# Stage A scheduling rework: activation loads and scaling moved to the Act engine, RMS statistics split from the load loop, norm-tile loads prefetched

A Trainium2 kernel in raw Bass for eight cores, reviewed for correctness before it was run.

## The reference

~~~python
import math
import jax, jax.numpy as jnp
from jax import lax
import numpy as np
D_MODEL = 4096
BATCH = 4
SEQ = 4096
DEPTH = 1
CHUNK = 64
N_META = 16
Q_BLOCK = 128
NEG_INF = -1e30
RMS_EPS = 1e-6
MIX_WIDTH = D_MODEL
DIFF_WIDTH = MIX_WIDTH // 2
MLA_WIDTH = MIX_WIDTH - DIFF_WIDTH
DIFF_HEAD_DIM = 128
DIFF_V_DIM = 2 * DIFF_HEAD_DIM
DIFF_HEADS = DIFF_WIDTH // DIFF_V_DIM
DIFF_QK_WIDTH = DIFF_HEADS * 2 * DIFF_HEAD_DIM
MLA_NOPE = 128
MLA_ROPE = 64
MLA_V_DIM = 128
MLA_HEADS = MLA_WIDTH // MLA_V_DIM
Q_LORA = 1536
KV_LORA = 512
ROPE_THETA = 10000.0
IN_SIZES = (DIFF_QK_WIDTH, DIFF_QK_WIDTH, DIFF_WIDTH, DIFF_WIDTH,
            Q_LORA, KV_LORA, MLA_ROPE, MLA_WIDTH)
IN_WIDTH = sum(IN_SIZES)
kernel_name = 'hybrid_diffattn_mla_meta_chunk_causal'
def _rms_norm(x, g):
    xf = x.astype(jnp.float32)
    y = xf * lax.rsqrt(jnp.mean(xf * xf, axis=-1, keepdims=True) + RMS_EPS)
    return (y * g.astype(jnp.float32)).astype(x.dtype)
def _rope(x, cos, sin):
    half = x.shape[-1] // 2
    x1, x2 = x[..., :half], x[..., half:]
    c = cos.astype(x.dtype)
    s = sin.astype(x.dtype)
    return jnp.concatenate([x1 * c - x2 * s, x1 * s + x2 * c], axis=-1)
def _alibi_slopes(n_heads):
    return 2.0 ** (-8.0 * jnp.arange(1, n_heads + 1, dtype=jnp.float32) / n_heads)
def _chunk_id(pos):
    return jnp.where(pos < N_META, 0, (pos - N_META) // CHUNK + 1)
def _chunk_causal_mask(q_pos, k_pos):
    return _chunk_id(k_pos)[None, :] <= _chunk_id(q_pos)[:, None]
def _sweep(attend, q_arrays, pos):
    meta_out = attend(tuple(q[:, :N_META] for q in q_arrays), pos[:N_META], N_META)
    total = pos.shape[0]
    n_blk = (total - N_META) // Q_BLOCK
    def to_blocks(q):
        r = q[:, N_META:]
        r = r.reshape((r.shape[0], n_blk, Q_BLOCK) + r.shape[2:])
        return jnp.moveaxis(r, 1, 0)
    blocks = tuple(to_blocks(q) for q in q_arrays)
    pos_blocks = pos[N_META:].reshape(n_blk, Q_BLOCK)
    out = lax.map(lambda xs: attend(xs[:-1], xs[-1], total), blocks + (pos_blocks,))
    out = jnp.moveaxis(out, 0, 1)
    out = out.reshape((out.shape[0], n_blk * Q_BLOCK) + out.shape[3:])
    return jnp.concatenate([meta_out, out], axis=1)
def _diff_attention(q, k, v, lam, pos, slopes):
    scale = DIFF_HEAD_DIM ** -0.5
    def attend(qb, q_pos, n_keys):
        (qb,) = qb
        kb = k[:, :n_keys]
        vb = v[:, :n_keys]
        k_pos = pos[:n_keys]
        dist = jnp.abs(q_pos[:, None] - k_pos[None, :]).astype(jnp.float32)
        bias = -slopes[:, None, None] * dist[None]
        s = jnp.einsum('bqhmd,bkhmd->bmhqk', qb, kb,
                       preferred_element_type=jnp.float32) * scale + bias
        s = jnp.where(_chunk_causal_mask(q_pos, k_pos), s, NEG_INF)
        p = jax.nn.softmax(s, axis=-1)
        w = p[:, 0] - lam * p[:, 1]
        return jnp.einsum('bhqk,bkhe->bqhe', w.astype(vb.dtype), vb)
    return _sweep(attend, (q,), pos)
def _mla_attention(q_nope, q_rope, k_nope, k_rope, v, pos):
    scale = (MLA_NOPE + MLA_ROPE) ** -0.5
    def attend(qb, q_pos, n_keys):
        qn, qr = qb
        k_pos = pos[:n_keys]
        s = (jnp.einsum('bqhd,bkhd->bhqk', qn, k_nope[:, :n_keys], preferred_element_type=jnp.float32)
             + jnp.einsum('bqhr,bkr->bhqk', qr, k_rope[:, :n_keys], preferred_element_type=jnp.float32)) * scale
        s = jnp.where(_chunk_causal_mask(q_pos, k_pos), s, NEG_INF)
        p = jax.nn.softmax(s, axis=-1)
        vb = v[:, :n_keys]
        return jnp.einsum('bhqk,bkhe->bqhe', p.astype(vb.dtype), vb)
    return _sweep(attend, (q_nope, q_rope), pos)
def _hybrid_layer(h, pos, cos, sin, slopes, lambda_init, norm_pre, w_in,
                  lq1, lk1, lq2, lk2, subln, g_cq, g_ckv, w_uq, w_ukv, w_out, norm_post):
    b, l, _ = h.shape
    u = _rms_norm(h, norm_pre)
    z = jnp.einsum('bld,de->ble', u, w_in)
    points = []
    acc = 0
    for size in IN_SIZES[:-1]:
        acc += size
        points.append(acc)
    dq, dk, dv, dg, cq, ckv, kr, mg = jnp.split(z, points, axis=-1)
    dq = dq.reshape(b, l, DIFF_HEADS, 2, DIFF_HEAD_DIM)
    dk = dk.reshape(b, l, DIFF_HEADS, 2, DIFF_HEAD_DIM)
    dv = dv.reshape(b, l, DIFF_HEADS, DIFF_V_DIM)
    f32 = jnp.float32
    lam = (jnp.exp(jnp.sum(lq1.astype(f32) * lk1.astype(f32)))
           - jnp.exp(jnp.sum(lq2.astype(f32) * lk2.astype(f32))) + lambda_init)
    oa = _diff_attention(dq, dk, dv, lam, pos, slopes)
    oa = _rms_norm(oa, subln) * (1.0 - lambda_init)
    out_a = oa.reshape(b, l, DIFF_WIDTH) * jax.nn.silu(dg)
    cq = _rms_norm(cq, g_cq)
    q = jnp.einsum('blr,re->ble', cq, w_uq).reshape(b, l, MLA_HEADS, MLA_NOPE + MLA_ROPE)
    q_nope, q_rope = q[..., :MLA_NOPE], q[..., MLA_NOPE:]
    q_rope = _rope(q_rope, cos[:, None, :], sin[:, None, :])
    ckv = _rms_norm(ckv, g_ckv)
    kv = jnp.einsum('blr,re->ble', ckv, w_ukv).reshape(b, l, MLA_HEADS, MLA_NOPE + MLA_V_DIM)
    k_nope, v = kv[..., :MLA_NOPE], kv[..., MLA_NOPE:]
    k_rope = _rope(kr, cos, sin)
    ob = _mla_attention(q_nope, q_rope, k_nope, k_rope, v, pos)
    out_b = ob.reshape(b, l, MLA_WIDTH) * jax.nn.silu(mg)
    mix = jnp.concatenate([out_a, out_b], axis=-1)
    y = jnp.einsum('ble,ed->bld', mix, w_out)
    return h + _rms_norm(y, norm_post)
def setup_inputs(seed: int = 0) -> dict:
    key = jax.random.key(seed)
    ks = jax.random.split(key, 16)
    f32 = jnp.float32
    nrm = lambda k, shape, s: jax.random.normal(k, shape, f32) * s
    gain = lambda k, shape: 1.0 + 0.02 * jax.random.normal(k, shape, f32)
    return {
        'x': nrm(ks[0], (BATCH, SEQ, D_MODEL), 1.0),
        'meta_tokens': nrm(ks[1], (N_META, D_MODEL), 1.0),
        'norm_pre': gain(ks[2], (DEPTH, D_MODEL)),
        'w_in': nrm(ks[3], (DEPTH, D_MODEL, IN_WIDTH), D_MODEL ** -0.5),
        'diff_lambda_q1': nrm(ks[4], (DEPTH, DIFF_HEAD_DIM), 0.1),
        'diff_lambda_k1': nrm(ks[5], (DEPTH, DIFF_HEAD_DIM), 0.1),
        'diff_lambda_q2': nrm(ks[6], (DEPTH, DIFF_HEAD_DIM), 0.1),
        'diff_lambda_k2': nrm(ks[7], (DEPTH, DIFF_HEAD_DIM), 0.1),
        'diff_subln': gain(ks[8], (DEPTH, DIFF_V_DIM)),
        'mla_norm_q': gain(ks[9], (DEPTH, Q_LORA)),
        'mla_norm_kv': gain(ks[10], (DEPTH, KV_LORA)),
        'w_uq': nrm(ks[11], (DEPTH, Q_LORA, MLA_HEADS * (MLA_NOPE + MLA_ROPE)), Q_LORA ** -0.5),
        'w_ukv': nrm(ks[12], (DEPTH, KV_LORA, MLA_HEADS * (MLA_NOPE + MLA_V_DIM)), KV_LORA ** -0.5),
        'w_out': nrm(ks[13], (DEPTH, MIX_WIDTH, D_MODEL), MIX_WIDTH ** -0.5),
        'norm_post': gain(ks[14], (DEPTH, D_MODEL)),
    }
def reference(x, meta_tokens, norm_pre, w_in, diff_lambda_q1, diff_lambda_k1, diff_lambda_q2,
              diff_lambda_k2, diff_subln, mla_norm_q, mla_norm_kv, w_uq, w_ukv, w_out, norm_post):
    b = x.shape[0]
    meta = jnp.broadcast_to(meta_tokens[None].astype(x.dtype), (b, N_META, x.shape[-1]))
    h = jnp.concatenate([meta, x], axis=1)
    total = h.shape[1]
    pos = jnp.arange(total, dtype=jnp.int32)
    inv_freq = 1.0 / (ROPE_THETA ** (jnp.arange(0, MLA_ROPE, 2, dtype=jnp.float32) / MLA_ROPE))
    ang = pos.astype(jnp.float32)[:, None] * inv_freq[None, :]
    cos, sin = jnp.cos(ang), jnp.sin(ang)
    slopes = _alibi_slopes(DIFF_HEADS)
    for layer in range(DEPTH):
        lambda_init = 0.8 - 0.6 * math.exp(-0.3 * layer)
        h = _hybrid_layer(h, pos, cos, sin, slopes, lambda_init, norm_pre[layer], w_in[layer],
                          diff_lambda_q1[layer], diff_lambda_k1[layer], diff_lambda_q2[layer],
                          diff_lambda_k2[layer], diff_subln[layer], mla_norm_q[layer],
                          mla_norm_kv[layer], w_uq[layer], w_ukv[layer], w_out[layer], norm_post[layer])
    return h[:, N_META:]
~~~

## The kernel before

This version passed the check below.

Parts that the change does not touch are left out, as marked.

~~~python
from contextlib import ExitStack
import numpy as np
import concourse.bass as bass
import concourse.mybir as mybir
from concourse.bass_utils import run_bass_kernel_spmd
F32 = mybir.dt.float32
BF16 = mybir.dt.bfloat16
AF = mybir.ActivationFunctionType
ALU = mybir.AluOpType
AX = mybir.AxisListType
ENGS = ['pe', 'act', 'dve', 'pool', 'sp']
SEM_CAP = 12000
DEBUG = False
class T:
    __slots__ = ('name', 'w', 'r')
    def __init__(self, name=''):
        self.name = name
        self.w = None
        self.r = []
class Op:
    __slots__ = ('eng', 'fn', 'raw', 'oth', 'dma', 'key', 'sig', 'sem', 'val', 'name')
class Prog:
# ... lines 23 to 90 left out
    def emit(self, stack):
# ... lines 92 to 100 left out
        def newsem(tag):
            nsem[0] += 1
            return stack.enter_context(nc.semaphore(f"s{nsem[0]}_{tag}"))
# ... lines 104 to 182 left out
D = 4096
KC = 32
NTOK = 4112
NOWN = 2048
INW = 12352
C_DQ, C_DK, C_DV, C_DG, C_CQ, C_CKV, C_KR, C_MG = 0, 2048, 4096, 6144, 8192, 9728, 10240, 10304
EPS = 1e-6
NEG = -30000.0
ARENA_BYTES = 207 * 1024
SLAB_COLS = [c0 + 256 * i for c0, n in ((C_DQ, 8), (C_DK, 8), (C_DV, 8), (C_DG, 8), (C_CQ, 6), (C_CKV, 2), (C_MG, 8)) for i in range(n)]
SLAB_OF = {c0: i for i, c0 in enumerate(SLAB_COLS)}
def _blocks(par):
    return [8 * j + 2 * i + o for j in range(4) for o in (1 - par, par) for i in range(4)]
def build_nc():
    nc = bass.Bass("TRN2", target_bir_lowering=False)
    dk = "ExternalOutput" if DEBUG else "Internal"
    def din(name, shape, dt=F32):
        return nc.dram_tensor(name, list(shape), dt, kind="ExternalInput").ap()
    def dscr(name, shape, dt):
        return nc.dram_tensor(name, list(shape), dt, kind=dk).ap()
# ... lines 203 to 223 left out
    out_d = nc.dram_tensor("out", [NOWN, D], F32, kind="ExternalOutput").ap()
    QD = dscr("QD", [16, 128, NOWN], BF16)
    KD = dscr("KD", [16, 128, NTOK], BF16)
    VD = dscr("VD", [NTOK, 2048], BF16)
    GD = dscr("GD", [NOWN, 2048], F32)
    QN = dscr("QN", [16, 128, NOWN], BF16)
    QR = dscr("QR", [8, 128, NOWN], BF16)
    KN = dscr("KN", [16, 128, NTOK], BF16)
    KR = dscr("KR", [128, NTOK], BF16)
    VM = dscr("VM", [NTOK, 2048], BF16)
    GM = dscr("GM", [NOWN, 2048], F32)
    MIX = dscr("MIX", [32, 128, NOWN], BF16)
    YS = dscr("YS", [NOWN, D], F32)
    CK = dscr("CK", [4, 128, NTOK], BF16)
    CQ = dscr("CQ", [12, 128, NOWN], BF16)
    UT = dscr("UT", [4, 128, 32, 512], BF16)
    RP = dscr("RP", [4, 512], F32)
    WOB = nc.dram_tensor("WOB", [8, 128, 16384], BF16, kind="Internal").ap()
    stack = ExitStack()
    with stack:
        arena_t = stack.enter_context(nc.sbuf_tensor("arena", [128, ARENA_BYTES // 4], F32))
        ps_t = stack.enter_context(nc.psum_tensor("ps", [128, 4096], F32))
        P = Prog(nc)
        bank = [ps_t[:, i * 512:(i + 1) * 512] for i in range(8)]
        Tb = [T(f"bank{i}") for i in range(8)]
        dram_T = {}
        def DT(*key):
            t = dram_T.get(key)
            if t is None:
                t = T(str(key))
                dram_T[key] = t
            return t
        A = Arena(arena_t[:], ARENA_BYTES)
# ... lines 257 to 259 left out
        onesf = A.alloc([128], F32)
        gpre = A.alloc([32], F32)
        gcq = A.alloc([12], F32)
        gckv = A.alloc([4], F32)
        gsubB = A.alloc([256], F32)
        lams = A.alloc([8], F32)
        Tc = T("consts")
        Tlam = T("lam")
        const_base = A.off
        ci = [0]
        def cload(dst, src):
            ci[0] += 1
            P.add('sp', lambda e: e.dma_start(out=dst, in_=src), writes=[Tc], dma=1, key=f'c{ci[0]}')
        cload(identf, ident_d)
        cload(gpre, gpre_d)
        cload(gcq, gcq_d)
        cload(gckv, gckv_d)
        cload(gsubB, gsub_d.partition_broadcast(128))
        P.add('dve', lambda e: e.tensor_copy(out=identb, in_=identf), reads=[Tc], writes=[Tc])
        P.add('dve', lambda e: e.memset(onesb, 1.0), writes=[Tc])
        P.add('dve', lambda e: e.memset(onesf, 1.0), writes=[Tc])
        P.add('dve', lambda e: e.tensor_scalar_mul(out=gsubB, in0=gsubB, scalar1=0.8), reads=[Tc], writes=[Tc])
        neglam = lams[:, 5:6]
        stage_a(nc, P, A, bank, Tb, DT, dict(
            xT=xT, xTm=xTm, w_in=w_in, w_kr=w_kr, w_uq=w_uq, w_ukv=w_ukv, KD=KD, VD=VD, GD=GD, QD=QD, QN=QN, QR=QR, KN=KN, KR=KR, VM=VM, GM=GM,
            CK=CK, CQ=CQ, UT=UT, RP=RP, onesb=onesb, onesf=onesf, identf=identf, gpre=gpre, gcq=gcq, gckv=gckv, gsubB=gsubB, Tc=Tc,
            lams=lams, Tlam=Tlam, lam4_d=lam4_d, cosk_d=cosk_d, sink_d=sink_d, cosq_d=cosq_d, sinq_d=sinq_d))
        P.barrier()
        if STAGES >= 2:
            stage_b(nc, P, A, const_base, bank, Tb, dict(ps=ps_t[:],
                identb=identb, onesb=onesb, Tc=Tc, neglam=neglam, Tlam=Tlam,
                abias_d=abias_d, b2d_d=b2d_d,
                QD=QD, KD=KD, VD=VD, GD=GD, QN=QN, QR=QR, KN=KN, KR=KR, VM=VM, GM=GM, MIX=MIX, w_out=w_out, WOB=WOB))
            P.barrier()
        if STAGES >= 3:
            stage_c(nc, P, A, const_base, bank, Tb, dict(MIX=MIX, YS=YS, w_out=w_out, xo=xo, gpost_d=gpost_d, out_d=out_d, WOB=WOB))
        else:
            A.off = const_base
            z = A.alloc([4096], F32)
# ... lines 299 to 301 left out
            for i in range(16):
                P.add('sp', lambda e, i=i: e.dma_start(out=out_d[i * 128:(i + 1) * 128, :], in_=z), reads=[Tz], writes=[To], dma=1, key='oz')
            P.barrier()
        P.emit(stack)
        print("semaphores used:", P.nsem, "ops:", {e: len(P.ops[e]) for e in ENGS})
    return nc
STAGES = 3
def stage_a(nc, P, A, bank, Tb, DT, c):
    xT, xTm, w_in, w_kr, w_uq, w_ukv = c['xT'], c['xTm'], c['w_in'], c['w_kr'], c['w_uq'], c['w_ukv']
    KD, VD, GD, QD, QN, QR, KN, KR, VM, GM = (c[k] for k in ['KD', 'VD', 'GD', 'QD', 'QN', 'QR', 'KN', 'KR', 'VM', 'GM'])
    CK, CQ, UT, RP = c['CK'], c['CQ'], c['UT'], c['RP']
    onesb, onesf, identf, gpre, gcq, gckv, gsubB, Tc = (c[k] for k in ['onesb', 'onesf', 'identf', 'gpre', 'gcq', 'gckv', 'gsubB', 'Tc'])
    uT = A.alloc([4, 32, 512], BF16, 'uT')
    TuT = [[T() for _ in range(32)] for _ in range(4)]
    uTm = A.alloc([32, 16], BF16)
    TuTm = T()
    slab_raw = [A.alloc([8192], BF16, 'slab') for _ in range(3)]
    Tslab = [T() for _ in range(3)]
    Rpre = A.alloc([2064], F32)
    TRp = [T() for _ in range(5)]
    rtok = A.alloc([33], F32)
    Trt = [[T() for _ in range(5)] for _ in range(2)]
    xfp = [(A.alloc([512], F32), T()) for _ in range(6)]
    fp = Rot(xfp[0:3])
    acc = A.alloc([512], F32)
    Tacc = T()
# ... lines 328 to 330 left out
    SSB = 7
    sqb = [None]
    def lam_of():
# ... lines 334 to 338 left out
        for i in range(4):
            P.add('sp', lambda e, i=i: e.dma_start(out=lt4[:, i, :], in_=c['lam4_d'][i:i + 1, :].partition_broadcast(128)), writes=[Tlt], dma=1, key=f'lam{i}')
        P.add('dve', lambda e: e.memset(lams, 0.0), writes=[Tlam])
        for i in range(2):
            P.add('dve', lambda e, i=i: e.tensor_mul(out=lw4[:, i, :], in0=lt4[:, 2 * i, :], in1=lt4[:, 2 * i + 1, :]), reads=[Tlt], writes=[Tlw])
            P.add('dve', lambda e, i=i: e.reduce_sum(out=lams[:, i:i + 1], in_=lw4[:, i, :], axis=AX.X), reads=[Tlw], writes=[Tlam])
            P.add('act', lambda e, i=i: e.activation(out=lams[:, 2 + i:3 + i], in_=lams[:, i:i + 1], func=AF.Exp), reads=[Tlam], writes=[Tlam])
        P.add('dve', lambda e: e.tensor_sub(out=lams[:, 4:5], in0=lams[:, 3:4], in1=lams[:, 2:3]), reads=[Tlam], writes=[Tlam])
        P.add('dve', lambda e: e.tensor_scalar_add(out=lams[:, 5:6], in0=lams[:, 4:5], scalar1=-0.2), reads=[Tlam], writes=[Tlam])
    def store(dst, src, srcT, dstTs):
        P.add('sp', lambda e: e.dma_start(out=dst, in_=src), reads=[srcT], writes=dstTs, dma=1, key=('st', id(srcT)))
    def rsqrt(dst, src, inv, rT, wT):
        P.add('dve', lambda e: e.tensor_scalar(out=dst, in0=src, scalar1=inv, scalar2=EPS, op0=ALU.mult, op1=ALU.add), reads=rT, writes=[wT])
        P.add('act', lambda e: e.activation(out=dst, in_=dst, func=AF.Sqrt), reads=[wT], writes=[wT])
        P.add('dve', lambda e: e.reciprocal(out=dst, in_=dst), reads=[wT], writes=[wT])
    def rtok_of(phase, t, nblk, n, row, Trow):
        b = mmb.next()
        for i in range(nblk):
            nt = min(128, n)
            P.add('pe', lambda e, i=i, nt=nt: e.matmul(bank[b][0:nt, i:i + 1], lhsT=row[:, 128 * i:128 * i + nt], rhs=identf[:, 0:1], start=True, stop=True),
                  reads=[Trow, Tc], writes=[Tb[b]])
        c0 = 16 * phase + 4 * t if t < 4 else 32
        nt = min(128, n)
        P.add('dve', lambda e: e.tensor_copy(out=rtok[0:nt, c0:c0 + nblk], in_=bank[b][0:nt, 0:nblk]), reads=[Tb[b]], writes=[Trt[phase][t]])
    def prep(phase, t, bufs, lead):
        mt = 2 * t + phase
        xr = Rot(bufs)
        held = []
        def load(k):
            xa, Txa = xr.next()
            P.add('sp', lambda e: e.dma_start(out=xa, in_=xT[mt][:, k, :]), writes=[Txa], dma=1, key=('x', id(Txa)))
            held.append((xa, Txa))
        for k in range(lead):
            load(k)
        for k in range(32):
            if k + lead < 32:
                load(k + lead)
            xa, Txa = held.pop(0)
            if phase == 0:
                P.add('dve', lambda e, xa=xa, k=k: e.tensor_scalar_mul(out=uT[:, t, k, :], in0=xa, scalar1=gpre[:, k:k + 1]), reads=[Txa, Tc], writes=[TuT[t][k]])
            else:
                sb, Tsb = stb.next()
                P.add('dve', lambda e, xa=xa, sb=sb, k=k: e.tensor_scalar_mul(out=sb, in0=xa, scalar1=gpre[:, k:k + 1]), reads=[Txa, Tc], writes=[Tsb])
                store(UT[t][:, k, :], sb, Tsb, [DT('UT', t, k)])
            if k == 0:
                P.add('act', lambda e, xa=xa: e.activation(out=acc, in_=xa, func=AF.Square), reads=[Txa], writes=[Tacc])
            else:
                P.add('act', lambda e, xa=xa: e.activation(out=xa, in_=xa, func=AF.Square), reads=[Txa], writes=[Txa])
                P.add('dve', lambda e, xa=xa: e.tensor_tensor(out=acc, in0=acc, in1=xa, op=ALU.add), reads=[Txa, Tacc], writes=[Tacc])
            yield
        yield
        P.add('pe', lambda e: e.matmul(bank[SSB], lhsT=onesf, rhs=acc, start=True, stop=True), reads=[Tacc, Tc], writes=[Tb[SSB]])
        yield
        if phase == 0:
            row, Trow = Rpre[:, 512 * t:512 * t + 512], TRp[t]
        else:
            row, Trow = acc, Tacc
        rsqrt(row, bank[SSB], 1.0 / D, [Tb[SSB]], Trow)
        yield
        yield
        rtok_of(phase, t, 4, 512, row, Trow)
        if phase == 1:
            P.add('sp', lambda e: e.dma_start(out=RP[t:t + 1, :], in_=row[0:1, :]), reads=[Trow], writes=[DT('RP', t)], dma=1, key='rp')
        yield
    def prep_meta():
        xa, Txa = fp.next()
        x3 = xa.rearrange("p (k t) -> p k t", k=32)
        P.add('sp', lambda e: e.dma_start(out=x3, in_=xTm), writes=[Txa], dma=1, key=('x', id(Txa)))
        P.add('dve', lambda e: e.tensor_tensor(out=uTm, in0=x3, in1=gpre.unsqueeze(2).to_broadcast([128, 32, 16]), op=ALU.mult), reads=[Txa, Tc], writes=[TuTm])
        P.add('act', lambda e: e.activation(out=xa, in_=xa, func=AF.Square), reads=[Txa], writes=[Txa])
        yield
        P.add('dve', lambda e: e.reduce_sum(out=Rpre[:, 2048:2064], in_=xa.rearrange("p (k t) -> p t k", k=32), axis=AX.X), reads=[Txa], writes=[TRp[4]])
        P.add('pe', lambda e: e.matmul(bank[SSB][:, 0:16], lhsT=onesf, rhs=Rpre[:, 2048:2064], start=True, stop=True), reads=[TRp[4], Tc], writes=[Tb[SSB]])
        rsqrt(Rpre[:, 2048:2064], bank[SSB][:, 0:16], 1.0 / D, [Tb[SSB]], TRp[4])
        yield
        rtok_of(0, 4, 1, 16, Rpre[:, 2048:2064], TRp[4])
        yield
    bg = [None]
    def tick():
        if bg[0] is not None:
            if next(bg[0], 'end') == 'end':
                bg[0] = None
    phase_ = [0]
    ticks_at = {15}
    def tile_of(t):
        ph = phase_[0]
        if t == 4:
            return dict(n=16, u=lambda k: uTm[:, k, :], Tu=lambda k: TuTm, R=Rpre[:, 2048:2064], TR=TRp[4], g0=0, rc=32, blks=[(0, 16)], Trt=Trt[0][4])
        return dict(n=512, u=lambda k: uT[:, t, k, :], Tu=lambda k: TuT[t][k], R=Rpre[:, 512 * t:512 * t + 512], TR=TRp[t], g0=16 + 1024 * t + 512 * ph, own0=512 * t,
                    rc=16 * ph + 4 * t, blks=[(128 * i, 128) for i in range(4)], Trt=Trt[ph][t])
    def mm_fm(ti, wv, Tw, col):
        b = mmb.next()
        n = ti['n']
        for k in range(32):
            P.add('pe', lambda e, k=k: e.matmul(bank[b][:, 0:n], lhsT=wv[:, k, col:col + 128], rhs=ti['u'](k), start=(k == 0), stop=(k == 31)),
                  reads=[Tw, ti['Tu'](k)], writes=[Tb[b]])
            if k in ticks_at:
                tick()
        return b
    def evac_scaled(b, ti, dst, dTs):
        n = ti['n']
        sb, Tsb = stb.next()
        P.add('dve', lambda e: e.tensor_tensor(out=sb[:, 0:n], in0=bank[b][:, 0:n], in1=ti['R'], op=ALU.mult), reads=[Tb[b], ti['TR']], writes=[Tsb])
        store(dst, sb[:, 0:n], Tsb, dTs)
    def job_fm(dst_fn):
        def run(t, buf, Tw):
            ti = tile_of(t)
            wv = buf.rearrange("p (k n) -> p k n", k=32)
            for blk in range(2):
                b = mm_fm(ti, wv, Tw, 128 * blk)
                dst, dTs = dst_fn(blk, ti)
                evac_scaled(b, ti, dst, dTs)
                tick()
        return run
    def job_kr(t, buf, Tw):
        ti = tile_of(t)
        n, g0 = ti['n'], ti['g0']
        wv = buf[:, 0:4096].rearrange("p (k n) -> p k n", k=32)
        b = mm_fm(ti, wv, Tw, 0)
        ck, Tck = fp.next()
        sk, Tsk = fp.next()
        P.add('sp', lambda e: e.dma_start(out=ck[:, 0:n], in_=c['cosk_d'][:, g0:g0 + n]), writes=[Tck], dma=1, key=('x', id(Tck)))
        P.add('sp', lambda e: e.dma_start(out=sk[:, 0:n], in_=c['sink_d'][:, g0:g0 + n]), writes=[Tsk], dma=1, key=('x', id(Tsk)))
        P.add('dve', lambda e: e.tensor_tensor(out=ck[:, 0:n], in0=ck[:, 0:n], in1=ti['R'], op=ALU.mult), reads=[Tck, ti['TR']], writes=[Tck])
        P.add('dve', lambda e: e.tensor_tensor(out=sk[:, 0:n], in0=sk[:, 0:n], in1=ti['R'], op=ALU.mult), reads=[Tsk, ti['TR']], writes=[Tsk])
        rotate(b, n, ck, Tck, sk, Tsk, KR[:, g0:g0 + n], [DT('KR', g0)])
        tick()
    def rotate(b, n, ck, Tck, sk, Tsk, dst, dTs, t1=None, Tt1=None):
        t2, Tt2 = fp.next()
        for q in range(4):
            s0, d0 = 32 * q, 32 * (q ^ 1)
            P.add('dve', lambda e, s0=s0, d0=d0: e.tensor_tensor(out=t2[d0:d0 + 32, 0:n], in0=bank[b][s0:s0 + 32, 0:n], in1=sk[s0:s0 + 32, 0:n], op=ALU.mult), reads=[Tb[b], Tsk], writes=[Tt2])
        if t1 is None:
            t1, Tt1 = ck, Tck
        P.add('dve', lambda e: e.tensor_tensor(out=t1[:, 0:n], in0=bank[b][:, 0:n], in1=ck[:, 0:n], op=ALU.mult), reads=[Tb[b], Tck], writes=[Tt1])
# ... lines 474 to 476 left out
    def job_tm(kind, sl):
        def run(t, buf, Tw):
            ti = tile_of(t)
            wv = buf.rearrange("p (k n) -> p k n", k=32)
            for bi, (c0, nt) in enumerate(ti['blks']):
                b = mmb.next()
                for k in range(32):
                    P.add('pe', lambda e, k=k, c0=c0, nt=nt, b=b: e.matmul(bank[b][0:nt, 0:256], lhsT=ti['u'](k)[:, c0:c0 + nt], rhs=wv[:, k, :], start=(k == 0), stop=(k == 31)),
                          reads=[Tw, ti['Tu'](k)], writes=[Tb[b]])
                rc = ti['rc'] + bi
                if kind == 'v':
                    sb, Tsb = stb.next()
                    P.add('act', lambda e, nt=nt, rc=rc, sb=sb, b=b: e.activation(out=sb[0:nt, 0:256], in_=bank[b][0:nt, 0:256], func=AF.Copy, scale=rtok[0:nt, rc:rc + 1]),
                          reads=[Tb[b], ti['Trt']], writes=[Tsb])
                    g0 = ti['g0'] + c0
                    store(VD[g0:g0 + nt, sl * 256:(sl + 1) * 256], sb[0:nt, 0:256], Tsb, [DT('VD', g0, sl)])
                else:
                    sf, Tsf = fp.next()
                    P.add('act', lambda e, rc=rc, sf=sf, b=b: e.activation(out=sf[:, 0:256], in_=bank[b][:, 0:256], func=AF.Silu, scale=rtok[:, rc:rc + 1]),
                          reads=[Tb[b], ti['Trt']], writes=[Tsf])
                    if kind == 'dg':
                        P.add('dve', lambda e, sf=sf: e.tensor_tensor(out=sf[:, 0:256], in0=sf[:, 0:256], in1=gsubB, op=ALU.mult), reads=[Tsf, Tc], writes=[Tsf])
                    o0 = ti['own0'] + c0
                    dst = GD if kind == 'dg' else GM
                    store(dst[o0:o0 + 128, sl * 256:(sl + 1) * 256], sf[:, 0:256], Tsf, [DT(kind, o0, sl)])
                if bi % 2 == 1 or nt < 128:
                    tick()
        return run
    def slabs_of(kv_only):
        out = []
        for sl in range(2):
            out.append(('w', C_CKV + 256 * sl, job_fm(lambda blk, ti, sl=sl: (CK[2 * sl + blk][:, ti['g0']:ti['g0'] + ti['n']], [DT('CK', ti['g0'], 2 * sl + blk)]))))
        for sl in range(8):
            out.append(('w', C_DK + 256 * sl, job_fm(lambda blk, ti, sl=sl: (KD[2 * sl + blk][:, ti['g0']:ti['g0'] + ti['n']], [DT('KD', ti['g0'], sl, blk)]))))
        out.insert(3, ('kr', 0, job_kr))
        for sl in range(8):
            out.append(('w', C_DV + 256 * sl, job_tm('v', sl)))
        if not kv_only:
            for sl in range(6):
                out.append(('w', C_CQ + 256 * sl, job_fm(lambda blk, ti, sl=sl: (CQ[2 * sl + blk][:, ti['own0']:ti['own0'] + 512], [DT('CQ', ti['own0'], 2 * sl + blk)]))))
            for sl in range(8):
                out.append(('w', C_DQ + 256 * sl, job_fm(lambda blk, ti, sl=sl: (QD[2 * sl + blk][:, ti['own0']:ti['own0'] + 512], [DT('QD', ti['own0'], sl, blk)]))))
            for sl in range(8):
                out.append(('w', C_DG + 256 * sl, job_tm('dg', sl)))
            for sl in range(8):
                out.append(('w', C_MG + 256 * sl, job_tm('mg', sl)))
        return out
    X, Y = slabs_of(True), slabs_of(False)
    every = X + Y
    loaded = []
    def load_upto(n):
        while len(loaded) < min(n, len(every)):
            i = len(loaded)
            kind, c0, _ = every[i]
            buf, Tw = slab_raw[i % 3], Tslab[i % 3]
            if kind == 'kr':
                P.add('pool', lambda e, buf=buf: [e.dma_start(out=buf[:, 0:4096], in_=w_kr)], writes=[Tw], dma=1, key=('w', i % 3))
            else:
                P.add('pool', lambda e, buf=buf, c0=c0: [e.dma_start(out=buf[:, 2048 * j:2048 * j + 2048], in_=w_in[SLAB_OF[c0]][:, 2048 * j:2048 * j + 2048]) for j in range(4)],
                      writes=[Tw], dma=4, key=('w', i % 3))
            loaded.append((buf, Tw))
    def run_slab(i, t):
        buf, Tw = loaded[i]
        every[i][2](t, buf, Tw)
    nX = len(X)
    def chain(*gens):
        for g in gens:
            yield from g
    load_upto(3)
    for _ in prep(0, 0, xfp, 5):
        pass
    ticks_at.clear()
    ticks_at.update((4, 9, 14, 19, 24, 29))
    for t in range(5):
        if t < 3:
            bg[0] = prep(0, t + 1, xfp, 5)
        elif t == 3:
            bg[0] = prep_meta()
        for i in range(3):
            run_slab(i, t)
        while bg[0] is not None:
            tick()
    ticks_at.clear()
    ticks_at.add(15)
    lam_of()
    bg[0] = chain(*[prep(1, t, xfp[3:6], 2) for t in range(4)])
    for i in range(3, nX - 2):
        load_upto(i + 3)
        for t in range(5):
            run_slab(i, t)
    load_upto(nX + 1)
    while bg[0] is not None:
        tick()
    for t in [4, 0, 1, 2, 3]:
        for i in (nX - 2, nX - 1):
            run_slab(i, t)
        if t < 4:
            for j in range(4):
                P.add('sp', lambda e, t=t, j=j: e.dma_start(out=uT[:, t, 8 * j:8 * j + 8, :], in_=UT[t][:, 8 * j:8 * j + 8, :]), reads=[DT('UT', t, k) for k in range(8 * j, 8 * j + 8)],
                      writes=TuT[t][8 * j:8 * j + 8], dma=1, key=('ut', t, j))
            P.add('sp', lambda e, t=t: e.dma_start(out=Rpre[:, 512 * t:512 * t + 512], in_=RP[t:t + 1, :].partition_broadcast(128)), reads=[DT('RP', t)], writes=[TRp[t]], dma=1, key=('rpl', t))
    phase_[0] = 1
    fp.items = xfp
    nE = len(every)
    for i in range(nX, nE - 2):
        load_upto(i + 3)
        for t in range(4):
            run_slab(i, t)
    load_upto(nE)
    def heir(*olds):
        t = T()
        for o in olds:
            t.r += list(o.r) + ([o.w] if o.w is not None else [])
        return t
    free = [(nE - 3) % 3, (nE - 2) % 3, (nE - 1) % 3]
    kvb = slab_raw[free[0]]
    Tkv = heir(Tslab[free[0]])
    raw = [kvb[:, 2048 * i:2048 * i + 2048].rearrange("p (k t) -> p k t", k=4) for i in range(2)]
    nrm = [kvb[:, 4096 + 2048 * i:4096 + 2048 * i + 2048].rearrange("p (k t) -> p k t", k=4) for i in range(2)]
    sqb[0] = Rot([(Rpre[:, 256 * i:256 * i + 256].bitcast(BF16), heir(TRp[0])) for i in range(2)])
    ropeq = [(Rpre[:, 512 + 512 * i:1024 + 512 * i], heir(TRp[1 + i])) for i in range(2)]
    Traw = [heir(Tkv) for _ in range(2)]
    Tnrm = [heir(Tkv) for _ in range(2)]
    kvt = []
    for t in range(4):
        kvt.append((16 + 1024 * t, 512))
    kvt.append((0, 16))
    for t in range(4):
        kvt.append((16 + 1024 * t + 512, 512))
    def norm_tile(raw_, Traw_, nrm_, Tnrm_, KC_, n, src, srcTs, gain, inv):
        P.add('sp', lambda e: e.dma_start(out=raw_[:, :, 0:n], in_=src), reads=srcTs, writes=[Traw_], dma=1, key=('raw', id(Traw_)))
        for _ in range(4):
            yield
        sq, Tsq = None, None
        for k in range(KC_ + 1):
            if k > 0:
                P.add('pe', lambda e, k=k, sq=sq: e.matmul(bank[SSB][:, 0:n], lhsT=onesb, rhs=sq[:, 0:n], start=(k == 1), stop=(k == KC_)), reads=[Tsq, Tc], writes=[Tb[SSB]])
            if k < KC_:
                sq, Tsq = sqb[0].next()
                P.add('act', lambda e, k=k, sq=sq: e.activation(out=sq[:, 0:n], in_=raw_[:, k, 0:n], func=AF.Square), reads=[Traw_], writes=[Tsq])
            yield
        rsqrt(acc[:, 0:n], bank[SSB][:, 0:n], inv, [Tb[SSB]], Tacc)
        yield
        for k in range(KC_):
            P.add('dve', lambda e, k=k: e.scalar_tensor_tensor(out=nrm_[:, k, 0:n], in0=raw_[:, k, 0:n], scalar=gain[:, k:k + 1], in1=acc[:, 0:n], op0=ALU.mult, op1=ALU.mult),
                  reads=[Traw_, Tacc, Tc], writes=[Tnrm_])
            if k % 4 == 3:
                yield
    def kv_prep(j):
        g0, n = kvt[j]
        return norm_tile(raw[j % 2], Traw[j % 2], nrm[j % 2], Tnrm[j % 2], 4, n, CK[:, :, g0:g0 + n].rearrange("c p t -> p c t"), [DT('CK', g0, k) for k in range(4)], gckv, 1.0 / 512)
    wkv, Twkv = uT[:, 0].rearrange("p k t -> p (k t)").rearrange("p (k n) -> p k n", k=4), heir()
    bg[0] = kv_prep(0)
    for t in range(4):
        for i in (nE - 2, nE - 1):
            run_slab(i, t)
        if t == 0:
            Twkv = heir(*TuT[0])
            P.add('pool', lambda e: [e.dma_start(out=wkv[:, k, :], in_=w_ukv[:, 4096 * k:4096 * k + 4096]) for k in range(4)], writes=[Twkv], dma=4, key='wkv')
    while bg[0] is not None:
        tick()
    uflat = uT.rearrange("p a k t -> p (a k t)")
    wq = uflat[:, 16384:16384 + 36864].rearrange("p (k n) -> p k n", k=12)
    Twq = heir(*(TuT[1] + TuT[2] + TuT[3]))
    P.add('pool', lambda e: [e.dma_start(out=wq[:, 3 * k:3 * k + 3, :], in_=w_uq[:, 9216 * k:9216 * k + 9216].rearrange("p (k n) -> p k n", k=3)) for k in range(4)], writes=[Twq], dma=4, key='wq')
    qraw = [slab_raw[free[1 + i]][:, 0:6144].rearrange("p (k t) -> p k t", k=12) for i in range(2)]
    Tqraw = [heir(Tslab[free[1 + i]]) for i in range(2)]
    for i in range(2):
        for j in range(4):
            stb.items.append((slab_raw[free[1 + i]][:, 6144 + 512 * j:6144 + 512 * j + 512], heir(Tslab[free[1 + i]])))
    qn0 = 16384 + 36864
    qnrm = [uflat[:, qn0 + 6144 * i:qn0 + 6144 * i + 6144].rearrange("p (k t) -> p k t", k=12) for i in range(2)]
    Tqnrm = [heir(*TuT[3]) for _ in range(2)]
    def q_prep(t):
        return norm_tile(qraw[t % 2], Tqraw[t % 2], qnrm[t % 2], Tqnrm[t % 2], 12, 512, CQ[:, :, 512 * t:512 * t + 512].rearrange("c p t -> p c t"), [DT('CQ', 512 * t, k) for k in range(12)], gcq, 1.0 / 1536)
    for j, (g0, n) in enumerate(kvt):
        bg[0] = kv_prep(j + 1) if j + 1 < len(kvt) else q_prep(0)
        cn, Tcn = nrm[j % 2], Tnrm[j % 2]
        def kn(h, cn=cn, Tcn=Tcn, n=n, g0=g0):
            b = mmb.next()
            for k in range(4):
                P.add('pe', lambda e, k=k: e.matmul(bank[b][:, 0:n], lhsT=wkv[:, k, 128 * h:128 * h + 128], rhs=cn[:, k, 0:n], start=(k == 0), stop=(k == 3)),
                      reads=[Twkv, Tcn], writes=[Tb[b]])
            sb, Tsb = stb.next()
            P.add('dve', lambda e: e.tensor_copy(out=sb[:, 0:n], in_=bank[b][:, 0:n]), reads=[Tb[b]], writes=[Tsb])
            store(KN[h][:, g0:g0 + n], sb[:, 0:n], Tsb, [DT('KN', h, g0)])
            tick()
        def vm(c0, g, cn=cn, Tcn=Tcn, n=n, g0=g0):
            nt = min(128, n)
            b = mmb.next()
# ... lines 667 to 669 left out
            sb, Tsb = stb.next()
            P.add('act', lambda e: e.activation(out=sb[0:nt, :], in_=bank[b][0:nt, :], func=AF.Copy), reads=[Tb[b]], writes=[Tsb])
            store(VM[g0 + c0:g0 + c0 + nt, 512 * g:512 * g + 512], sb[0:nt, :], Tsb, [DT('VM', g0 + c0, g)])
            tick()
        vms = [(c0, g) for c0 in range(0, n, 128) for g in range(4)]
        for h in range(16):
            kn(h)
            if h < len(vms):
                vm(*vms[h])
        while bg[0] is not None:
            tick()
    for t in range(4):
        if t < 3:
            bg[0] = q_prep(t + 1)
        cn, Tcn = qnrm[t % 2], Tqnrm[t % 2]
        cq_, Tcq_ = ropeq[0]
        sq_, Tsq_ = ropeq[1]
        for h in range(16):
# ... lines 688 to 691 left out
            sb, Tsb = stb.next()
            P.add('act', lambda e, b=b, sb=sb: e.activation(out=sb, in_=bank[b], func=AF.Copy), reads=[Tb[b]], writes=[Tsb])
            store(QN[h][:, 512 * t:512 * t + 512], sb, Tsb, [DT('QN', h, t)])
            tick()
            if h % 2 == 1:
                pair = h // 2
                if pair == 0:
                    P.add('sp', lambda e, t=t: e.dma_start(out=cq_, in_=c['cosq_d'][:, 512 * t:512 * t + 512]), writes=[Tcq_], dma=1, key='cq')
                    P.add('sp', lambda e, t=t: e.dma_start(out=sq_, in_=c['sinq_d'][:, 512 * t:512 * t + 512]), writes=[Tsq_], dma=1, key='sq')
                b = mmb.next()
                for k in range(12):
                    P.add('pe', lambda e, b=b, pair=pair, k=k, cn=cn: e.matmul(bank[b], lhsT=wq[:, k, 2048 + 128 * pair:2048 + 128 * pair + 128], rhs=cn[:, k, :], start=(k == 0), stop=(k == 11)),
                          reads=[Twq, Tcn], writes=[Tb[b]])
                rotate(b, 512, cq_, Tcq_, sq_, Tsq_, QR[pair][:, 512 * t:512 * t + 512], [DT('QR', pair, t)], *fp.next())
                tick()
        while bg[0] is not None:
            tick()
def stage_b(nc, P, A, const_base, bank, Tb, c):
    identb, Tc, neglam, Tlam = c['identb'], c['Tc'], c['neglam'], c['Tlam']
    QD, KD, VD, GD, QN, QR, KN, KR, VM, GM, MIX = (c[k] for k in ['QD', 'KD', 'VD', 'GD', 'QN', 'QR', 'KN', 'KR', 'VM', 'GM', 'MIX'])
    w_out, WOB = c['w_out'], c['WOB']
    ps_all = c['ps']
    VP = 260
# ... lines 715 to 717 left out
    KRT = A.alloc([NTOK], BF16)
    KRT2 = A.alloc([NTOK], BF16)
    epsc = A.alloc([1], F32)
    Tt = T('tables')
    P.add('sp', lambda e: e.dma_start(out=abias, in_=c['abias_d']), writes=[Tt], dma=1, key='tb1')
    P.add('pool', lambda e: e.dma_start(out=b2d, in_=c['b2d_d']), writes=[Tt], dma=1, key='tb3')
    P.add('sp', lambda e: e.dma_start(out=KRT, in_=KR), writes=[Tt], dma=1, key='tb4')
    P.add('sp', lambda e: e.dma_start(out=KRT2, in_=KR), writes=[Tt], dma=1, key='tb6')
    P.add('dve', lambda e: e.memset(KRT[64:128, :], 0.0), reads=[Tt], writes=[Tt])
    P.add('dve', lambda e: e.memset(KRT2[0:64, :], 0.0), reads=[Tt], writes=[Tt])
# ... lines 728 to 732 left out
    PT = Rot([(A.alloc([512], BF16), T()) for _ in range(8)])
# ... lines 734 to 745 left out
    OB = [3, 4, 5, 6]
    TB = 7
    def load_kt(src):
        buf, Tk = KTb.next()
        P.add('pool', lambda e: e.dma_start(out=buf, in_=src), writes=[Tk], dma=1, key=('kt', id(Tk)))
        return buf, Tk
    def load_qt(src, rot):
        buf, Tq = rot.next()
        P.add('pool', lambda e: e.dma_start(out=buf, in_=src), writes=[Tq], dma=1, key=('qt', id(Tq)))
        return buf, Tq
    def load_v(src, col0, parts):
# ... lines 757 to 764 left out
        def fn(e):
# ... lines 766 to 770 left out
            return ins
        P.add('pool', fn, writes=[Tv], dma=3 * parts, key=('v', id(Tv)))
        return vb, vm, Tv
    tiles = []
    def make_unit(src, hb, scale, G, mid_fin, end_fin, pre=None):
        mla = hb is None
        E = 128 if mla else 256
        seq = [(None, None)] + [(p, w) for p in range(2 * G + 2) for w in range(2)]
        for idx, (p, own) in enumerate(seq):
            first = idx == 0
            if p is None:
                k0, nk, mt = 0, 16, 0
            else:
                mt = 1 + 8 * (p // 4) + (p % 4) + 4 * own
                k0, nk = 16 + 128 * (mt - 1), 128
            qbs = [1] if p == 2 * G + 1 else [0, 1]
            mask_qb = p - 2 * G if (p is not None and p >= 2 * G) else None
            st = {}
            def qk(st=st, k0=k0, nk=nk, qbs=qbs, mask_qb=mask_qb, own=own):
                sbk = Sb.next()
                st['sbk'] = sbk
                S = bank[sbk]
                q0 = 128 * qbs[0]
                for m in range(2):
                    KT, Tk, QT, Tq = src['K'][m] + src['Q'][m]
                    steps = [(KT[:, k0:k0 + nk], QT[:, 256 * G + q0:256 * G + 256], [Tk, Tq], q0, 256)]
                    if mla:
                        QRT, Tqr = src['QR']
                        steps.append(((KRT if m == 0 else KRT2)[:, k0:k0 + nk], QRT[:, 256 * G + q0:256 * G + 256], [Tt, Tqr], q0, 256))
                    if mask_qb is not None:
                        if not own:
# ... lines 802 to 808 left out
                    for i, (lh, rh, rT, a, b_) in enumerate(steps):
                        P.add('pe', lambda e, lh=lh, rh=rh, a=a, b_=b_, m=m, i=i, n=len(steps): e.matmul(S[0:nk, 256 * m + a:256 * m + b_], lhsT=lh, rhs=rh, start=(i == 0), stop=(i == n - 1)),
                              reads=rT, writes=[Tb[sbk]])
            def ex(st=st, nk=nk, qbs=qbs, mt=mt):
                sbk = st['sbk']
                pt, Tpt = PT.next()
# ... lines 815 to 823 left out
                for qs, col in segs:
# ... lines 825 to 830 left out
                    else:
                        ci_ = (G * 33 + mt) * 9 + col
                        P.add('act', lambda e, o_=o_, i_=i_, ci_=ci_: e.activation(out=o_, in_=i_, func=AF.Exp, bias=abias[0:nk, ci_:ci_ + 1], scale=scale),
                              reads=[Tb[sbk], Tt], writes=[Tpt])
            def pv(qb, st=st, nk=nk, mt=mt, first=first, p=p, own=own):
                pt, Tpt = st['pt'], st['Tpt']
                vb, vm, Tv = src['V']
# ... lines 838 to 974 left out
    LOOK = 2
    LAG = 3
# ... lines 977 to 996 left out
def stage_c(nc, P, A, const_base, bank, Tb, c):
    MIX, YS, w_out, xo, gpost_d, out_d = c['MIX'], c['YS'], c['w_out'], c['xo'], c['gpost_d'], c['out_d']
    WOB = c['WOB']
# ... lines 1000 to 1020 left out
    TYS = {}
# ... lines 1022 to 1148 left out
_NC_CACHE = {}
# ... lines 1150 to 1164 left out
~~~

## The change

The change shortens stalls in stage A. Phase-0 loads of `xT` are issued from the Act queue, and the gain scaling into `uT` moves from Vector to Act. The tail of `prep` becomes a separate generator `stats`, which runs after the first matmul group of the tile so that the PE does not wait for the sum of squares. The low-rank norm tiles are loaded two ahead through `kv_load` and `q_load`, and the second and third weight slabs are held back so that the first activations arrive sooner.

~~~diff
--- before.py
+++ after.py
@@ -359,24 +359,24 @@
                   reads=[Trow, Tc], writes=[Tb[b]])
         c0 = 16 * phase + 4 * t if t < 4 else 32
         nt = min(128, n)
         P.add('dve', lambda e: e.tensor_copy(out=rtok[0:nt, c0:c0 + nblk], in_=bank[b][0:nt, 0:nblk]), reads=[Tb[b]], writes=[Trt[phase][t]])
-    def prep(phase, t, bufs, lead):
+    def prep(phase, t, bufs, lead, q):
         mt = 2 * t + phase
         xr = Rot(bufs)
         held = []
         def load(k):
             xa, Txa = xr.next()
-            P.add('sp', lambda e: e.dma_start(out=xa, in_=xT[mt][:, k, :]), writes=[Txa], dma=1, key=('x', id(Txa)))
+            P.add(q, lambda e: e.dma_start(out=xa, in_=xT[mt][:, k, :]), writes=[Txa], dma=1, key=('x', id(Txa)))
             held.append((xa, Txa))
         for k in range(lead):
             load(k)
         for k in range(32):
             if k + lead < 32:
                 load(k + lead)
             xa, Txa = held.pop(0)
             if phase == 0:
-                P.add('dve', lambda e, xa=xa, k=k: e.tensor_scalar_mul(out=uT[:, t, k, :], in0=xa, scalar1=gpre[:, k:k + 1]), reads=[Txa, Tc], writes=[TuT[t][k]])
+                P.add('act', lambda e, xa=xa, k=k: e.activation(out=uT[:, t, k, :], in_=xa, func=AF.Copy, scale=gpre[:, k:k + 1]), reads=[Txa, Tc], writes=[TuT[t][k]])
             else:
                 sb, Tsb = stb.next()
                 P.add('dve', lambda e, xa=xa, sb=sb, k=k: e.tensor_scalar_mul(out=sb, in0=xa, scalar1=gpre[:, k:k + 1]), reads=[Txa, Tc], writes=[Tsb])
                 store(UT[t][:, k, :], sb, Tsb, [DT('UT', t, k)])
@@ -385,22 +385,25 @@
             else:
                 P.add('act', lambda e, xa=xa: e.activation(out=xa, in_=xa, func=AF.Square), reads=[Txa], writes=[Txa])
                 P.add('dve', lambda e, xa=xa: e.tensor_tensor(out=acc, in0=acc, in1=xa, op=ALU.add), reads=[Txa, Tacc], writes=[Tacc])
             yield
-        yield
+    def stats(phase, t):
         P.add('pe', lambda e: e.matmul(bank[SSB], lhsT=onesf, rhs=acc, start=True, stop=True), reads=[Tacc, Tc], writes=[Tb[SSB]])
         yield
         if phase == 0:
             row, Trow = Rpre[:, 512 * t:512 * t + 512], TRp[t]
         else:
             row, Trow = acc, Tacc
         rsqrt(row, bank[SSB], 1.0 / D, [Tb[SSB]], Trow)
-        yield
-        yield
+        for _ in range(3):
+            yield
         rtok_of(phase, t, 4, 512, row, Trow)
         if phase == 1:
             P.add('sp', lambda e: e.dma_start(out=RP[t:t + 1, :], in_=row[0:1, :]), reads=[Trow], writes=[DT('RP', t)], dma=1, key='rp')
         yield
+    def idle(n):
+        for _ in range(n):
+            yield
     def prep_meta():
         xa, Txa = fp.next()
         x3 = xa.rearrange("p (k t) -> p k t", k=32)
         P.add('sp', lambda e: e.dma_start(out=x3, in_=xTm), writes=[Txa], dma=1, key=('x', id(Txa)))
@@ -413,8 +416,10 @@
         yield
         rtok_of(0, 4, 1, 16, Rpre[:, 2048:2064], TRp[4])
         yield
     bg = [None]
+    early = [None]
+    after = [None]
     def tick():
         if bg[0] is not None:
             if next(bg[0], 'end') == 'end':
                 bg[0] = None
@@ -445,8 +450,12 @@
             ti = tile_of(t)
             wv = buf.rearrange("p (k n) -> p k n", k=32)
             for blk in range(2):
                 b = mm_fm(ti, wv, Tw, 128 * blk)
+                if early[0] is not None:
+                    for _ in early[0]:
+                        pass
+                    early[0] = None
                 dst, dTs = dst_fn(blk, ti)
                 evac_scaled(b, ti, dst, dTs)
                 tick()
         return run
@@ -532,35 +541,41 @@
             if kind == 'kr':
                 P.add('pool', lambda e, buf=buf: [e.dma_start(out=buf[:, 0:4096], in_=w_kr)], writes=[Tw], dma=1, key=('w', i % 3))
             else:
                 P.add('pool', lambda e, buf=buf, c0=c0: [e.dma_start(out=buf[:, 2048 * j:2048 * j + 2048], in_=w_in[SLAB_OF[c0]][:, 2048 * j:2048 * j + 2048]) for j in range(4)],
-                      writes=[Tw], dma=4, key=('w', i % 3))
+                      reads=[after[0]] if after[0] is not None else [], writes=[Tw], dma=4, key=('w', i % 3))
             loaded.append((buf, Tw))
     def run_slab(i, t):
         buf, Tw = loaded[i]
         every[i][2](t, buf, Tw)
     nX = len(X)
     def chain(*gens):
         for g in gens:
             yield from g
+    load_upto(1)
+    gen = prep(0, 0, xfp, 5, 'act')
+    for _ in gen:
+        pass
+    after[0] = TuT[0][16]
     load_upto(3)
-    for _ in prep(0, 0, xfp, 5):
-        pass
+    after[0] = None
     ticks_at.clear()
     ticks_at.update((4, 9, 14, 19, 24, 29))
     for t in range(5):
-        if t < 3:
-            bg[0] = prep(0, t + 1, xfp, 5)
-        elif t == 3:
-            bg[0] = prep_meta()
+        if t < 4:
+            early[0] = stats(0, t)
+            if t < 3:
+                bg[0] = prep(0, t + 1, xfp, 5, 'act')
+            else:
+                bg[0] = prep_meta()
         for i in range(3):
             run_slab(i, t)
         while bg[0] is not None:
             tick()
     ticks_at.clear()
     ticks_at.add(15)
     lam_of()
-    bg[0] = chain(*[prep(1, t, xfp[3:6], 2) for t in range(4)])
+    bg[0] = chain(*[g for t in range(4) for g in (prep(1, t, xfp[3:6], 2, 'sp'), idle(5), stats(1, t))])
     for i in range(3, nX - 2):
         load_upto(i + 3)
         for t in range(5):
             run_slab(i, t)
@@ -602,12 +617,11 @@
         kvt.append((16 + 1024 * t, 512))
     kvt.append((0, 16))
     for t in range(4):
         kvt.append((16 + 1024 * t + 512, 512))
-    def norm_tile(raw_, Traw_, nrm_, Tnrm_, KC_, n, src, srcTs, gain, inv):
+    def load_raw(raw_, Traw_, n, src, srcTs):
         P.add('sp', lambda e: e.dma_start(out=raw_[:, :, 0:n], in_=src), reads=srcTs, writes=[Traw_], dma=1, key=('raw', id(Traw_)))
-        for _ in range(4):
-            yield
+    def norm_tile(raw_, Traw_, nrm_, Tnrm_, KC_, n, gain, inv, next_load):
         sq, Tsq = None, None
         for k in range(KC_ + 1):
             if k > 0:
                 P.add('pe', lambda e, k=k, sq=sq: e.matmul(bank[SSB][:, 0:n], lhsT=onesb, rhs=sq[:, 0:n], start=(k == 1), stop=(k == KC_)), reads=[Tsq, Tc], writes=[Tb[SSB]])
@@ -619,37 +633,51 @@
         yield
         for k in range(KC_):
             P.add('dve', lambda e, k=k: e.scalar_tensor_tensor(out=nrm_[:, k, 0:n], in0=raw_[:, k, 0:n], scalar=gain[:, k:k + 1], in1=acc[:, 0:n], op0=ALU.mult, op1=ALU.mult),
                   reads=[Traw_, Tacc, Tc], writes=[Tnrm_])
-            if k % 4 == 3:
+            if k % 2 == 1:
                 yield
+        next_load()
+        yield
+    def kv_load(j):
+        if j < len(kvt):
+            g0, n = kvt[j]
+            load_raw(raw[j % 2], Traw[j % 2], n, CK[:, :, g0:g0 + n].rearrange("c p t -> p c t"), [DT('CK', g0, k) for k in range(4)])
     def kv_prep(j):
         g0, n = kvt[j]
-        return norm_tile(raw[j % 2], Traw[j % 2], nrm[j % 2], Tnrm[j % 2], 4, n, CK[:, :, g0:g0 + n].rearrange("c p t -> p c t"), [DT('CK', g0, k) for k in range(4)], gckv, 1.0 / 512)
+        return norm_tile(raw[j % 2], Traw[j % 2], nrm[j % 2], Tnrm[j % 2], 4, n, gckv, 1.0 / 512, lambda: kv_load(j + 2))
+    kv_load(0)
+    kv_load(1)
     wkv, Twkv = uT[:, 0].rearrange("p k t -> p (k t)").rearrange("p (k n) -> p k n", k=4), heir()
-    bg[0] = kv_prep(0)
     for t in range(4):
+        if t == 1:
+            bg[0] = kv_prep(0)
         for i in (nE - 2, nE - 1):
             run_slab(i, t)
         if t == 0:
             Twkv = heir(*TuT[0])
             P.add('pool', lambda e: [e.dma_start(out=wkv[:, k, :], in_=w_ukv[:, 4096 * k:4096 * k + 4096]) for k in range(4)], writes=[Twkv], dma=4, key='wkv')
     while bg[0] is not None:
         tick()
     uflat = uT.rearrange("p a k t -> p (a k t)")
+    qraw = [slab_raw[free[1 + i]][:, 0:6144].rearrange("p (k t) -> p k t", k=12) for i in range(2)]
+    Tqraw = [heir(Tslab[free[1 + i]]) for i in range(2)]
+    def q_load(t):
+        if t < 4:
+            load_raw(qraw[t % 2], Tqraw[t % 2], 512, CQ[:, :, 512 * t:512 * t + 512].rearrange("c p t -> p c t"), [DT('CQ', 512 * t, k) for k in range(12)])
+    q_load(0)
+    q_load(1)
     wq = uflat[:, 16384:16384 + 36864].rearrange("p (k n) -> p k n", k=12)
     Twq = heir(*(TuT[1] + TuT[2] + TuT[3]))
     P.add('pool', lambda e: [e.dma_start(out=wq[:, 3 * k:3 * k + 3, :], in_=w_uq[:, 9216 * k:9216 * k + 9216].rearrange("p (k n) -> p k n", k=3)) for k in range(4)], writes=[Twq], dma=4, key='wq')
-    qraw = [slab_raw[free[1 + i]][:, 0:6144].rearrange("p (k t) -> p k t", k=12) for i in range(2)]
-    Tqraw = [heir(Tslab[free[1 + i]]) for i in range(2)]
     for i in range(2):
         for j in range(4):
             stb.items.append((slab_raw[free[1 + i]][:, 6144 + 512 * j:6144 + 512 * j + 512], heir(Tslab[free[1 + i]])))
     qn0 = 16384 + 36864
     qnrm = [uflat[:, qn0 + 6144 * i:qn0 + 6144 * i + 6144].rearrange("p (k t) -> p k t", k=12) for i in range(2)]
     Tqnrm = [heir(*TuT[3]) for _ in range(2)]
     def q_prep(t):
-        return norm_tile(qraw[t % 2], Tqraw[t % 2], qnrm[t % 2], Tqnrm[t % 2], 12, 512, CQ[:, :, 512 * t:512 * t + 512].rearrange("c p t -> p c t"), [DT('CQ', 512 * t, k) for k in range(12)], gcq, 1.0 / 1536)
+        return norm_tile(qraw[t % 2], Tqraw[t % 2], qnrm[t % 2], Tqnrm[t % 2], 12, 512, gcq, 1.0 / 1536, lambda: q_load(t + 2))
     for j, (g0, n) in enumerate(kvt):
         bg[0] = kv_prep(j + 1) if j + 1 < len(kvt) else q_prep(0)
         cn, Tcn = nrm[j % 2], Tnrm[j % 2]
         def kn(h, cn=cn, Tcn=Tcn, n=n, g0=g0):
~~~

## The check

The check is the build for the chip, then a run in the instruction-level simulator with its race detector on. The run must end, and the outputs must be finite and agree with the reference within bounds. The ways it can end:

A. it passes
B. a data race: two accesses to the same memory (SBUF, PSUM or DRAM) that nothing orders, a PSUM bank conflict among them
C. a semaphore race: a wait that different increments can meet, or an increment or clear that is not ordered with a wait and can change what the wait sees
D. deadlock or hang: instructions wait on each other for ever, whether the build finds the cycle, the simulator stops, or the run times out
E. NaN or inf turns up in an output or on the way
F. wrong values: finite, but they differ from the reference by more than the check allows
G. a read of memory that was never written or still holds another tile's data, or an access out of bounds
H. the build refuses the kernel: no space, an operand or instruction that the hardware rules do not allow, or a check of the builder such as low-precision accumulation
I. the chip stops the program with an error

## The review, before the run

**`acc` across `prep` and `stats` (least trust).** There is one `acc` buffer and one `Tacc`. `prep(0, t)` fills it: k=0 overwrites it with `activation(out=acc, in_=xa, func=AF.Square)`, and k=1..31 add to it. Before the change, the reduction `matmul(bank[SSB], lhsT=onesf, rhs=acc, ...)` was in the same generator, so it was always queued before the next tile's k=0.

Now the loop sets `early[0] = stats(0, t)` and, in the same trip, `bg[0] = prep(0, t + 1, xfp, 5, 'act')`. `job_fm` calls `b = mm_fm(ti, wv, Tw, 128 * blk)` first and drains `early[0]` only afterwards. Inside `mm_fm`, `ticks_at` is (4, 9, 14, 19, 24, 29), so six ticks advance `prep(0, t+1)`. The first tick already performs the k=0 overwrite of `acc`, and the other five add k=1..5.

When `stats(0, t)` is queued, `acc` therefore holds six of 32 chunks of tile t+1. The dependency tracker orders these accesses faithfully in program order, so no race follows; the order itself is wrong.

With unit-variance inputs the mean is about 768/4096 = 0.19, so `Rpre` for tile t is about 2.3 instead of about 1, and it belongs to other tokens. `rtok_of` copies the same row into `rtok`. This happens for t = 0, 1, 2. At t = 3 the background is `prep_meta`, which does not touch `acc`, so tile 3 is right.

**Does the error reach the output?** CK is normalised again by `norm_tile`, so a per-token scale there nearly cancels. KD and KR are scaled by `ti['R']` and VD by `rtok`, with no later per-key normalisation. 1536 of 4112 keys carry K, rope-K and diff V about 2.3 times too large. Softmax weights and the value mix change well beyond bf16 noise, and the final norm of `y` cannot undo it. All values remain finite.

**Phase 1.** `chain` runs `prep(1,t)`, `idle(5)`, `stats(1,t)` strictly in turn, so `acc` is consumed, including the RP store, before it is overwritten. Safe.

**Act-issued loads.** Load k+5 reuses the buffer of chunk k-1. For k-1 ≥ 1 the last reader is the Vector add, which itself waited for the Act square, so the wait on Vector covers the Act reads. For chunk 0 there is no Vector reader: load 6 overwrites a buffer read only by Act's own Copy and Square. This needs a completion wait on Act from an Act-issued DMA. If `Prog` skips same-engine write-after-read waits even for DMAs, that is a race. That part of `emit` is not shown.

**Semaphore key `('x', id(Txa))`.** It is now incremented from Act and later from SP. All Act loads precede all SP uses of these tiles in program order, and each new load waits for the previous readers. Counts stay monotone.

**Deadlock.** Every dependency points backward in program order and engines run in order. `reads=[after[0]]` is added after `prep(0,0)` has queued the write of `TuT[0][16]`. No cycle.

**Prefetched norm loads.** `kv_load(j + 2)` and `q_load(t + 2)` come after the last Vector read of the same raw buffer, tracked through `Traw_`. `kv_load(0)` and `kv_load(1)` target the slab `nE-3`, whose jobs are done. `q_load` follows the last slabs, and its heirs hold their readers. Out-of-range indices are guarded. Safe.

**Operands and PSUM.** `AF.Copy` with a per-partition scale already appears in `job_tm`. `rtok_of` takes a fresh bank from `mmb`, while `SSB` is separate and tracked by `Tb`. No new allocation is made.

Chances: A 0.06, B 0.13, C 0.03, D 0.02, E 0.01, F 0.71, G 0.01, H 0.02, I 0.01.

Forecast: F

## The result

The version gave wrong values.

~~~text
output 0 (4, 4096, 4096): relative error 5.067e-01 (under 2e-2 is asked for); farthest at (3, 1683, 970): 4.003073692321777 for -1.6330010890960693
~~~

## The repair

A later version passed the same check. Against the failing version:

~~~diff
--- before.py
+++ after.py
@@ -358,47 +358,45 @@
             P.add('pe', lambda e, i=i, nt=nt: e.matmul(bank[b][0:nt, i:i + 1], lhsT=row[:, 128 * i:128 * i + nt], rhs=identf[:, 0:1], start=True, stop=True),
                   reads=[Trow, Tc], writes=[Tb[b]])
         c0 = 16 * phase + 4 * t if t < 4 else 32
         nt = min(128, n)
         P.add('dve', lambda e: e.tensor_copy(out=rtok[0:nt, c0:c0 + nblk], in_=bank[b][0:nt, 0:nblk]), reads=[Tb[b]], writes=[Trt[phase][t]])
     def prep(phase, t, bufs, lead, q):
         mt = 2 * t + phase
         xr = Rot(bufs)
         held = []
+        sm, Tsm = (Rpre[:, 512 * t:512 * t + 512], TRp[t]) if phase == 0 else (acc, Tacc)
         def load(k):
             xa, Txa = xr.next()
             P.add(q, lambda e: e.dma_start(out=xa, in_=xT[mt][:, k, :]), writes=[Txa], dma=1, key=('x', id(Txa)))
             held.append((xa, Txa))
         for k in range(lead):
             load(k)
         for k in range(32):
             if k + lead < 32:
                 load(k + lead)
             xa, Txa = held.pop(0)
             if phase == 0:
                 P.add('act', lambda e, xa=xa, k=k: e.activation(out=uT[:, t, k, :], in_=xa, func=AF.Copy, scale=gpre[:, k:k + 1]), reads=[Txa, Tc], writes=[TuT[t][k]])
             else:
                 sb, Tsb = stb.next()
                 P.add('dve', lambda e, xa=xa, sb=sb, k=k: e.tensor_scalar_mul(out=sb, in0=xa, scalar1=gpre[:, k:k + 1]), reads=[Txa, Tc], writes=[Tsb])
                 store(UT[t][:, k, :], sb, Tsb, [DT('UT', t, k)])
             if k == 0:
-                P.add('act', lambda e, xa=xa: e.activation(out=acc, in_=xa, func=AF.Square), reads=[Txa], writes=[Tacc])
+                P.add('act', lambda e, xa=xa: e.activation(out=sm, in_=xa, func=AF.Square), reads=[Txa], writes=[Tsm])
             else:
                 P.add('act', lambda e, xa=xa: e.activation(out=xa, in_=xa, func=AF.Square), reads=[Txa], writes=[Txa])
-                P.add('dve', lambda e, xa=xa: e.tensor_tensor(out=acc, in0=acc, in1=xa, op=ALU.add), reads=[Txa, Tacc], writes=[Tacc])
+                P.add('dve', lambda e, xa=xa: e.tensor_tensor(out=sm, in0=sm, in1=xa, op=ALU.add), reads=[Txa, Tsm], writes=[Tsm])
             yield
     def stats(phase, t):
-        P.add('pe', lambda e: e.matmul(bank[SSB], lhsT=onesf, rhs=acc, start=True, stop=True), reads=[Tacc, Tc], writes=[Tb[SSB]])
+        row, Trow = (Rpre[:, 512 * t:512 * t + 512], TRp[t]) if phase == 0 else (acc, Tacc)
+        P.add('pe', lambda e: e.matmul(bank[SSB], lhsT=onesf, rhs=row, start=True, stop=True), reads=[Trow, Tc], writes=[Tb[SSB]])
         yield
-        if phase == 0:
-            row, Trow = Rpre[:, 512 * t:512 * t + 512], TRp[t]
-        else:
-            row, Trow = acc, Tacc
         rsqrt(row, bank[SSB], 1.0 / D, [Tb[SSB]], Trow)
         for _ in range(3):
             yield
         rtok_of(phase, t, 4, 512, row, Trow)
         if phase == 1:
             P.add('sp', lambda e: e.dma_start(out=RP[t:t + 1, :], in_=row[0:1, :]), reads=[Trow], writes=[DT('RP', t)], dma=1, key='rp')
         yield
     def idle(n):
         for _ in range(n):
~~~

## Which parts matter

Each of these was run through the same check:

- only the part of the repair at lines 367 to 367 (from `def load(k):`) of the failing version: gave wrong values, as before

## Why

The fault is that one accumulator serves two tiles whose lifetimes now overlap. In the failing version `prep` sums squares into `acc`: chunk 0 overwrites it with `activation(out=acc, in_=xa, func=AF.Square)`, and chunks 1 to 31 add to it. Only `stats` reads the total, through `matmul(bank[SSB], lhsT=onesf, rhs=acc, start=True, stop=True)`.

Before the change both halves lay in one generator, so the matmul of tile t was queued before tile t+1 began. After it, a trip sets `early[0] = stats(0, t)` and `bg[0] = prep(0, t + 1, xfp, 5, 'act')` together. `job_fm` runs `b = mm_fm(ti, wv, Tw, 128 * blk)` first and drains `early[0]` afterwards.

The first `mm_fm` of the trip ticks at k = 4, 9, 14, 19, 24 and 29. Each tick advances `prep(0, t + 1)` to its next `yield`, which is one chunk. The first tick overwrites `acc` with chunk 0 of tile t+1, and the other five add chunks 1 to 5. When `stats(0, t)` is queued, `acc` holds 6 of 32 chunks of the wrong tile.

With unit-variance inputs the mean square is about 6·128/4096 = 0.19, so `rsqrt` gives about 2.3 where about 1 is due, for other tokens. This happens for t = 0, 1 and 2. At t = 3 the background is `prep_meta`, which leaves `acc` alone. Phase 1 chains `prep`, `idle(5)` and `stats` strictly in turn.

So 1536 key positions get a wrong `Rpre` row, and a wrong `rtok` copied from it. The diff keys `KD`, the rotated `KR` and the diff values `VD` carry that scale to the attention. `CK` is normalised again per token, so there it nearly cancels. The values are finite and wrong, as in the relative error 5.067e-01. The dependency tracker orders every access to `acc` as queued, so a race is not what results.

The repair gives each phase-0 tile its own accumulator, `sm, Tsm = (Rpre[:, 512 * t:512 * t + 512], TRp[t]) if phase == 0 else (acc, Tacc)`. The Square and the add write `sm`, and `stats` takes the same slice as `row`, feeds it to the matmul and overwrites it in place with the reciprocal root. `prep(0, t + 1)` now writes slice t+1 while `stats(0, t)` reads slice t. This cures the fault and keeps the new overlap.

The `sm, Tsm` line is needed but does nothing alone: the run of the part at `def load(k):` still gave wrong values, because nothing used the name yet. The writes to `sm` and the read of `row` must change together. Removing the old `row, Trow` block in `stats` only moves that choice above the matmul. For phase 1 the names still resolve to `acc`, so nothing changes there.

The Act-issued loads, the Copy scaling, the held-back slabs and the prefetched norm loads are unchanged in the repaired version, which passed, so they did not cause this failure. Draining `early[0]` before `mm_fm` should also give right values, at the price of the stall that the change meant to avoid (not run).

The evidence does not derive the figure 5.067e-01, nor tie the farthest element to one tile. The writes to `sm` without the change in `stats`, or the reverse, were not run.

## On a chip

The fault should do the same harm on a chip: the queued order itself puts the overwrite of `acc` before the matmul that sums it, so the norm factors are wrong with no error raised. This rests on the code and on the simulator's comparison with the reference; no chip run is shown.

## The review in hindsight

The review was right in letter and cause. The deciding step was to set `early[0]` beside `bg[0]` and read `job_fm` in call order: `mm_fm`, with its six ticks, comes before the drain of `early[0]`. It then counted the chunks: "`acc` therefore holds six of 32 chunks of tile t+1." It also named the trips that go wrong, the one that does not, and why phase 1 is safe, and it separated wrong order from missing order.

Following the scale to the output mattered too. `CK` is renormalised and would have hidden the fault, while `KD`, `KR` and `VD` are not.

The chance left for a race rested on chunk 0 of the Act-issued loads and on `emit`, parts of which are left out above. The repaired version keeps those loads and passed the check with the race detector on. That doubt could not be closed from the lines printed, so it is no flaw.

## What to carry to other kernels

When a generator is split so that its tail runs later, list each buffer the tail reads and check whether the next instance of the head writes it before the tail is queued. Count the ticks between the two in call order. A dependency tracker that orders accesses as queued reports nothing when the queued order is itself wrong; here the comparison with the reference showed it. A cure that keeps the overlap gives each instance its own buffer and moves every writer and reader to it together.
